# A change to a kernel

A Trainium2 kernel in Tile for eight cores. Each change is traced through the code before it is run; then its result is given, and at the end why.

## The inputs

From the reference program:

~~~python
D_MODEL = 1024
BATCH = 1
SEQ = 256
DEPTH = 2
CHUNK = 64
N_MIXERS = 2
N_HEADS_A = 16
HEAD_DIM_A = D_MODEL // N_HEADS_A
LEFT_CHUNKS = 8
BAND = (LEFT_CHUNKS + 1) * CHUNK
REL_CLIP = 128
N_HEADS_B = 16
HEAD_DIM_B = D_MODEL // N_HEADS_B
SB_BLOCK = 128
D_FF = 2816
ALPHA = (2.0 * DEPTH) ** 0.25
BETA = (8.0 * DEPTH) ** -0.25
LN_EPS = 1e-5
N_A_LAYERS = (DEPTH + N_MIXERS - 1) // N_MIXERS
N_B_LAYERS = DEPTH // N_MIXERS
kernel_name = "hybrid_chunked_relbias_stickbreaking_macaron_deepnorm"
_drawn_inputs = setup_float32
def setup_float32(seed: int = 0) -> dict:
    key = jax.random.key(0)
    ks = jax.random.split(key, 16)
    d_sc = D_MODEL ** -0.5
    f_sc = D_FF ** -0.5
    x = jax.random.normal(ks[0], (BATCH, SEQ, D_MODEL), jnp.float32)
    def qkv_weights(k, n):
        kq, kk, kv = jax.random.split(k, 3)
        wq = jax.random.normal(kq, (n, D_MODEL, D_MODEL), jnp.float32) * d_sc
        wk = jax.random.normal(kk, (n, D_MODEL, D_MODEL), jnp.float32) * d_sc
        wv = jax.random.normal(kv, (n, D_MODEL, D_MODEL), jnp.float32) * (d_sc * BETA)
        return jnp.concatenate([wq, wk, wv], axis=-1)
    w_qkv_a = qkv_weights(ks[1], N_A_LAYERS)
    w_o_a = jax.random.normal(ks[2], (N_A_LAYERS, D_MODEL, D_MODEL), jnp.float32) * (d_sc * BETA)
    rel_bias = jax.random.normal(ks[3], (2 * REL_CLIP + 1, N_HEADS_A), jnp.float32) * 0.5
    w_qkv_b = qkv_weights(ks[4], N_B_LAYERS)
    w_o_b = jax.random.normal(ks[5], (N_B_LAYERS, D_MODEL, D_MODEL), jnp.float32) * (d_sc * BETA)
    ffn_w_gate = jax.random.normal(ks[6], (DEPTH, 2, D_MODEL, D_FF), jnp.float32) * d_sc
    ffn_w_up = jax.random.normal(ks[7], (DEPTH, 2, D_MODEL, D_FF), jnp.float32) * d_sc
    ffn_w_down = jax.random.normal(ks[8], (DEPTH, 2, D_FF, D_MODEL), jnp.float32) * (f_sc * BETA)
    ln_g = 1.0 + 0.02 * jax.random.normal(ks[9], (DEPTH, 3, D_MODEL), jnp.float32)
    ln_b = 0.02 * jax.random.normal(ks[10], (DEPTH, 3, D_MODEL), jnp.float32)
    return {"x": x, "w_qkv_a": w_qkv_a, "w_o_a": w_o_a, "rel_bias": rel_bias,
            "w_qkv_b": w_qkv_b, "w_o_b": w_o_b, "ffn_w_gate": ffn_w_gate,
            "ffn_w_up": ffn_w_up, "ffn_w_down": ffn_w_down, "ln_g": ln_g, "ln_b": ln_b}
def setup_float32(seed=0):
    import zlib
    import numpy as np
    out = dict(_drawn_inputs(seed))
    spreads = {}
    factors = {'rel_bias': 4.443}
    for name, (base, spread) in spreads.items():
        noise = np.random.default_rng([zlib.crc32(name.encode()), seed]).standard_normal(out[name].shape)
        drawn = base * np.exp(spread * noise) if base else spread * noise
        out[name] = __import__('jax').numpy.asarray(drawn.astype(out[name].dtype))
    for name, factor in factors.items():
        out[name] = (out[name] * factor).astype(out[name].dtype)
    return out
def setup_inputs():
    return {k: jnp.asarray(v).astype(jnp.bfloat16) for k, v in setup_float32(0).items()}
~~~

## The kernel

This version passes the check below.

~~~python
import concourse.bass as bass
from concourse import mybir
BF = mybir.dt.bfloat16
F32 = mybir.dt.float32
AF = mybir.ActivationFunctionType
ALU = mybir.AluOpType
AX = mybir.AxisListType
R8 = ("core_a", "core_b", "hbm")
D, S, DFF = 1024, 256, 2816
DT = D // 128
HALF = 128
NS = {"f": [(0, 0, 512, 512), (1, 0, 256, 512), (1, 256, 256, 513)],
      "a": [(0, 0, 256, 512), (0, 256, 256, 513), (1, 0, 256, 512), (1, 256, 256, 513)]}
DX = 514
OWN = 16
FC = DFF // 8
FT = [0, 128, FC - 128]
ALPHA = 4.0 ** 0.25
EPS = 1e-5
NEG = -1.0e30
BIG = 1.0e18
def input_shard_spec():
    return {
        "w_o_a": (None, R8, None),
        "w_o_b": (None, R8, None),
        "rel_bias": (None, R8),
        "ffn_w_gate": (None, None, None, R8),
        "ffn_w_up": (None, None, None, R8),
        "ffn_w_down": (None, None, R8, None),
    }
def kernel(tc, ins, outs):
    nc = tc.nc
    x, out = ins["x"], outs[0]
    from contextlib import ExitStack
    with ExitStack() as ctx:
        const = ctx.enter_context(tc.sbuf_pool(name="const", bufs=1))
        wpool = ctx.enter_context(tc.sbuf_pool(name="weights", bufs=1))
        xch = ctx.enter_context(tc.sbuf_pool(name="xch", bufs=1))
        sb = ctx.enter_context(tc.sbuf_pool(name="sb", bufs=2))
        pmm = ctx.enter_context(tc.psum_pool(name="pmm", bufs=4))
        pdn = ctx.enter_context(tc.psum_pool(name="pdn", bufs=2))
        pln = ctx.enter_context(tc.psum_pool(name="pln", bufs=2))
        pid = nc.sync.partition_id()
        xt = const.tile([128, 2, D], BF, name="xt")
        xo = const.tile([2 * OWN, D], BF, name="xo")
        gbt = const.tile([96, 128], BF, name="gbt")
        tb = const.tile([128, 2, 2], BF, name="tb")
        tb2 = const.tile([1, 2], BF, name="tb2")
        wg, wu, wd = {}, {}, {}
        for i in range(2):
            for j in range(2):
                wg[i, j] = wpool.tile([128, DT, FC], BF, name=f"wg{i}{j}")
                wu[i, j] = wpool.tile([128, DT, FC], BF, name=f"wu{i}{j}")
                wd[i, j] = wpool.tile([128, 3, D], BF, name=f"wd{i}{j}")
        wqkv = [wpool.tile([128, DT, 3, 128], BF, name=f"wqkv{i}") for i in range(2)]
        wo = [wpool.tile([128, 1, D], BF, name=f"wo{i}") for i in range(2)]
        def ld_gate(i, j, k0, k1):
            return nc.sync.dma_start(out=wg[i, j][:, k0:k1, :], in_=ins["ffn_w_gate"][i, j].rearrange("(k p) f -> p k f", p=128)[:, k0:k1, :])
        def ld_up(i, j, k0, k1):
            return nc.sync.dma_start(out=wu[i, j][:, k0:k1, :], in_=ins["ffn_w_up"][i, j].rearrange("(k p) f -> p k f", p=128)[:, k0:k1, :])
        def ld_down(i, j, part=None):
            src = ins["ffn_w_down"][i, j]
            r = []
            if part != 1:
                r.append(nc.sync.dma_start(out=wd[i, j][:, 0:2, :], in_=src[0:256, :].rearrange("(k p) d -> p k d", p=128)))
            if part != 0:
                r.append(nc.sync.dma_start(out=wd[i, j][32:128, 2, :], in_=src[256:352, :]))
            return tuple(r)
        def ld_qkv(i, c):
            w = ins["w_qkv_a" if i == 0 else "w_qkv_b"][0]
            return nc.sync.dma_start(
                out=wqkv[i][:, :, c, :],
                in_=w.rearrange("(k p) f -> p k f", p=128)[:, :, bass.ds(pid * 128 + c * D, 128)])
        def ld_wo(i):
            return nc.sync.dma_start(out=wo[i][:, 0, :], in_=ins["w_o_a" if i == 0 else "w_o_b"][0])
        nc.sync.dma_start(out=xt[:, 0, :], in_=x[0, 0:128, :])
        ld_gate(0, 0, 0, 4)
        ld_gate(0, 0, 4, 8)
        nc.sync.dma_start(out=xt[:, 1, :], in_=x[0, 128:256, :])
        ld_up(0, 0, 0, 4)
        ld_up(0, 0, 4, 8)
        nc.scalar.dma_start(out=tb[:], in_=ins["rel_bias"][0:256, :].rearrange("(c p) h -> p c h", p=128))
        nc.scalar.dma_start(out=tb2[:], in_=ins["rel_bias"][256:257, :])
        for h in range(2):
            nc.sync.dma_start(out=xo[h * OWN:(h + 1) * OWN, :], in_=x[0, bass.ds(pid * OWN + h * HALF, OWN), :])
        ld_down(0, 0)
        nc.sync.dma_start(out=gbt[0:48, :], in_=ins["ln_g"].rearrange("i j (k p) -> (i j k) p", p=128))
        nc.sync.dma_start(out=gbt[48:96, :], in_=ins["ln_b"].rearrange("i j (k p) -> (i j k) p", p=128))
        ident = const.tile([128, 128], BF, name="ident")
        nc.gpsimd.memset(ident[:], 0.0)
        nc.gpsimd.affine_select(out=ident[:], in_=ident[:], compare_op=ALU.not_equal, fill=1.0, base=0,
                                pattern=[[-1, 128]], channel_multiplier=1)
        antij = const.tile([128, 128], BF, name="antij")
        nc.gpsimd.memset(antij[:], 0.0)
        nc.gpsimd.affine_select(out=antij[:], in_=antij[:], compare_op=ALU.not_equal, fill=1.0, base=-127,
                                pattern=[[1, 128]], channel_multiplier=1)
        nc.scalar.preload_act_table_set("natural_log_exp_and_others")
        eps = const.tile([128, 1], F32, name="eps")
        negm = const.tile([128, 128], BF, name="negm")
        ones = const.tile([128, 128], BF, name="ones")
        one1 = const.tile([1, 128], BF, name="one1")
        identf = const.tile([32, 32], F32, name="identf")
        self_ = const.tile([128, OWN], F32, name="self")
        sel = const.tile([128, OWN], BF, name="sel")
        nsel8 = const.tile([128, DT, OWN], BF, name="nsel8")
        warm = const.tile([128, 512], BF, name="warm")
        ntri = const.tile([128, 128], F32, name="ntri")
        nones = const.tile([128, 128], F32, name="nones")
        nc.gpsimd.memset(nones[:], -1.0)
        nc.gpsimd.affine_select(out=ntri[:], in_=nones[:], compare_op=ALU.is_ge, fill=0.0, base=0,
                                pattern=[[-1, 128]], channel_multiplier=1)
        def constants():
            nc.vector.memset(warm[:], 0.0)
            nc.vector.memset(eps[:], EPS)
            nc.gpsimd.memset(wd[0, 0][0:32, 2, :], 0.0)
            nc.gpsimd.memset(negm[:], 0.0)
            nc.gpsimd.affine_select(out=negm[:], in_=negm[:], compare_op=ALU.is_gt, fill=NEG, base=0,
                                    pattern=[[-1, 128]], channel_multiplier=1)
            for ij in ((0, 1), (1, 0), (1, 1)):
                nc.gpsimd.memset(wd[ij][0:32, 2, :], 0.0)
            nc.vector.memset(ones[:], 1.0 / D)
            nc.vector.memset(one1[:], 1.0)
            nc.vector.tensor_copy(identf[:], ident[0:32, 0:32])
            nc.vector.tensor_reduce(out=self_[:], in_=ident[:].rearrange("p (r t) -> p t r", r=8), axis=AX.X, op=ALU.add)
            nc.vector.tensor_copy(sel[:], self_[:])
            nc.vector.tensor_scalar_mul(nsel8[:], self_[:].unsqueeze(1).to_broadcast([128, DT, OWN]), -1.0 / D)
        xT0 = [const.tile([128, DT, HALF], BF, name=f"xT0{h}") for h in range(2)]
        def load_xT(h):
            for n in range(2):
                tp = pdn.tile([128, 4, HALF], BF, name="tp", tag="dn")
                for k in range(4):
                    nc.tensor.transpose(tp[:, k, :], xt[:, h, (n * 4 + k) * 128:(n * 4 + k + 1) * 128], ident[:])
                (nc.scalar.copy if n else nc.vector.tensor_copy)(xT0[h][:, n * 4:(n + 1) * 4, :], tp[:])
        def warm_up(n):
            wp = pdn.tile([128, 512], F32, name="wp", tag="dn")
            for _ in range(n):
                nc.tensor.matmul(wp[:], warm[:, 0:128], warm[:], start=True, stop=True)
        gb = const.tile([128, 96], F32, name="gb")
        mbs = const.tile([128, 6], F32, name="mbs")
        bc = const.tile([128, 48], F32, name="bc")
        bbf = const.tile([128, 48], BF, name="bbf")
        def load_ln_consts():
            gp = pln.tile([128, 96], BF, name="gp", tag="ln")
            nc.tensor.transpose(gp[:], gbt[:], ident[0:96, 0:96])
            nc.vector.tensor_copy(gb[:], gp[:])
            nc.vector.tensor_copy(bbf[:], gb[:, 48:96])
        def setup_ln_consts():
            bp = pln.tile([128, 48], F32, name="bp", tag="ln")
            nc.tensor.matmul(bp[:], ones[:], bbf[:], start=True, stop=True)
            nc.vector.tensor_reduce(out=mbs[:], in_=bp[:].rearrange("p (l k) -> p l k", l=6), axis=AX.X, op=ALU.add)
            nc.vector.tensor_tensor(out=bc[:].rearrange("p (l k) -> p l k", l=6), in0=gb[:, 48:96].rearrange("p (l k) -> p l k", l=6),
                                    in1=mbs[:].unsqueeze(2).to_broadcast([128, 6, DT]), op=ALU.subtract)
            nc.vector.tensor_scalar_mul(bc[:], bc[:], ALPHA)
        ax = {}
        def setup_residual():
            xp = pln.tile([128, DT, 2 * OWN], BF, name="xp", tag="ln")
            for k in range(DT):
                nc.tensor.transpose(xp[:, k, :], xo[:, k * 128:(k + 1) * 128], ident[0:2 * OWN, 0:2 * OWN])
            xs = const.tile([128, DT, 2 * OWN], BF, name="xs")
            nc.vector.tensor_copy(xs[:], xp[:])
            mp = pln.tile([128, 2 * OWN], F32, name="mp", tag="ln")
            for k in range(DT):
                nc.tensor.matmul(mp[:], ones[:], xs[:, k, :], start=(k == 0), stop=(k == DT - 1))
            xc = const.tile([128, DT, 2 * OWN], F32, name="xc")
            nc.vector.tensor_tensor(out=xc[:], in0=xs[:], in1=mp[:].unsqueeze(1).to_broadcast([128, DT, 2 * OWN]), op=ALU.subtract)
            for h in range(2):
                ax[h] = sb.tile([128, DT, OWN], F32, name=f"ax{h}")
                nc.vector.tensor_scalar_mul(ax[h][:], xc[:, :, h * OWN:(h + 1) * OWN], ALPHA)
        scr = nc.dram_tensor("relscr", [2, 384], BF)
        biasF = const.tile([128, 2, 256], BF, name="biasF")
        def setup_bias():
            rp = pln.tile([2, 384], F32, name="rp", tag="ln")
            nc.tensor.matmul(rp[:, 256:384], tb[:, 0, :], antij[:], start=True, stop=True)
            nc.tensor.matmul(rp[:, 128:256], tb[:, 1, :], antij[:], start=True, stop=True)
            nc.tensor.matmul(rp[:, 0:128], tb2[:], one1[:], start=True, stop=True)
            rb = const.tile([2, 384], BF, name="rb")
            nc.vector.tensor_copy(rb[:], rp[:])
            nc.sync.dma_start(out=scr[:, :], in_=rb[:])
            ld_qkv(0, 0)
            for h in range(2):
                base = scr[h, :]
                src = bass.AP(tensor=base.tensor, offset=base.offset, ap=[[1, 128], [1, 256]])
                nc.sync.dma_start(out=biasF[:, h, :], in_=src)
        NL = 6
        plan = [("f", 0, 0), ("a", 0), ("f", 0, 1), ("f", 1, 0), ("a", 1), ("f", 1, 1)]
        recv = {(l, h): [xch.tile([128, DX], BF, name=f"recv{l}{h}{n}") for n in range(2)] for l in range(NL) for h in range(2)}
        full = {(l, h): [xch.tile([128, 8, DT // 2, OWN], BF, name=f"full{l}{h}{n}") for n in range(2)] for l in range(NL - 1) for h in range(2)}
        outf = {h: [xch.tile([128, D // 2], BF, name=f"outf{h}{n}") for n in range(2)] for h in range(2)}
        shared = [t[:] for p in list(recv.values()) + list(full.values()) + list(outf.values()) for t in p]
        cc = ctx.enter_context(tc.collective(replica_groups=[list(range(8))], shared_outs=shared, sems=8 * NL))
        sems = iter(cc.sems)
        pending = []
        def load_behind(ins):
            if ins is not None and pending:
                for f in pending.pop(0):
                    r = f()
                    for d in (r if isinstance(r, tuple) else (r,)):
                        tc.add_manual_dep(d.ins, ins.ins.name,
                                          mybir.DependencyInfo(mybir.DependencyClass.Sync, mybir.DependencyReason.DATA),
                                          reason="load behind exchange")
        def exchange(dst, src, behind, **kw):
            s = next(sems)
            inc = cc.remote_dma_broadcast_einops(dst, src, remote_sem=s, **kw)
            cc.wait_inc(s, inc, acquire=[dst], expected_ns=1600)
            load_behind(behind)
        def xk(l, h, k):
            if l == 0:
                return xT0[h][:, k, :].rearrange("p (r t) -> p r t", r=8)
            return full[l - 1, h][k // 4][:, :, k % 4, :]
        parts = {(n, h): [const.tile([128, DX], BF, name=f"part{n}{h}{q}") for q in range(2)] for n in range(2) for h in range(2)}
        for p in parts.values():
            nc.gpsimd.memset(p[0][:, DX - 1:DX], 0.0)
        def scatter(l, h, lhs_list, w, scale):
            nk = len(lhs_list)
            pieces = NS[plan[l][0]]
            for n, (q, c0, cw, ca) in enumerate(pieces):
                part = parts[l % 2, h][q]
                on_dve = n % 2 == 1
                ps = (pmm if on_dve else pdn).tile([128, cw], F32, name="dn", tag="mm" if on_dve else "dn")
                for kk, lhs in enumerate(lhs_list):
                    nc.tensor.matmul(ps[:], lhs, w[:, kk, q * 512 + c0:q * 512 + c0 + cw], start=(kk == 0), stop=(kk == nk - 1))
                acc = part[:, ca:ca + 1]
                with nc.allow_low_precision(reason="the engine sums in float32; the sums are rounded once, as the rows are"):
                    if on_dve:
                        done = nc.vector.tensor_scalar(part[:, c0:c0 + cw], ps[:], scale, None, op0=ALU.mult, op1=ALU.add, accum_out=acc)
                    else:
                        done = nc.scalar.activation(part[:, c0:c0 + cw], ps[:], AF.Copy, scale=scale, accum_out=acc)
                if q == 0 and pieces[n + 1][0] == 1:
                    exchange(recv[l, h][0][:], part[:], None, rearrange="R (S t) f -> S (R t) f")
                    yield
            exchange(recv[l, h][1][:], part[:], done, rearrange="R (S t) f -> S (R t) f")
        def ffn(l, h, i, j):
            hT = sb.tile([128, 3, HALF], BF, name="hT")
            sg = sb.tile([128, 3, HALF], F32, name="sg")
            def mm(t, w, f, n, k0=0, k1=DT):
                for k in range(k0, k1):
                    nc.tensor.matmul(t[:, n, :].rearrange("p (r t) -> p r t", r=8), w[i, j][:, k, FT[f]:FT[f] + 128], xk(l, h, k),
                                     start=(k == 0 and n == 0), stop=(k == DT - 1), skip_group_check=True)
            s01, s2 = sg[:, 0:2, :], sg[:, 2, :]
            g01 = pmm.tile([128, 2, HALF], F32, name="g01", tag="mm")
            mm(g01, wg, 0, 0, 0, 4)
            mm(g01, wg, 1, 1, 0, 4)
            yield
            mm(g01, wg, 0, 0, 4, 8)
            mm(g01, wg, 1, 1, 4, 8)
            nc.scalar.activation(s01, g01[:], AF.Exp, scale=-1.0)
            nc.vector.tensor_scalar_min(s01, s01, BIG)
            g2 = pmm.tile([128, 1, HALF], F32, name="g2", tag="mm")
            mm(g2, wg, 2, 0)
            nc.scalar.activation(s2, g2[:, 0, :], AF.Exp, scale=-1.0)
            nc.vector.tensor_scalar_min(s2, s2, BIG)
            yield
            nc.scalar.activation(s01, s01, AF.Ln, bias=1.0)
            nc.scalar.activation(s01, s01, AF.Exp, scale=-1.0)
            yield
            nc.scalar.activation(s2, s2, AF.Ln, bias=1.0)
            nc.scalar.activation(s2, s2, AF.Exp, scale=-1.0)
            nc.vector.tensor_tensor(out=s01, in0=s01, in1=g01[:], op=ALU.mult)
            yield
            up, utag = (pln, "ln") if l == 0 and h == 0 else (pmm, "mm")
            u01 = up.tile([128, 2, HALF], F32, name="u01", tag=utag)
            mm(u01, wu, 0, 0)
            mm(u01, wu, 1, 1)
            u2 = up.tile([128, 1, HALF], F32, name="u2", tag=utag)
            mm(u2, wu, 2, 0, 0, 2)
            nc.vector.tensor_tensor(out=hT[:, 0:2, :], in0=s01, in1=u01[:], op=ALU.mult)
            nc.vector.tensor_tensor(out=s2, in0=s2, in1=g2[:, 0, :], op=ALU.mult)
            yield
            mm(u2, wu, 2, 0, 2, 8)
            nc.vector.tensor_tensor(out=hT[:, 2, :], in0=s2, in1=u2[:, 0, :], op=ALU.mult)
            yield
            yield from scatter(l, h, [hT[:, f, :] for f in range(3)], wd[i, j], 0.5)
        kT = [const.tile([128, S], BF, name=f"kT{i}") for i in range(2)]
        vv = [const.tile([128, 2, 128], BF, name=f"vv{i}") for i in range(2)]
        qz = {}
        for h in range(2):
            for hd in range(2):
                qz[h, hd] = const.tile([128, HALF], BF, name=f"qz{h}{hd}")
                nc.gpsimd.memset(qz[h, hd][(1 - hd) * 64:(1 - hd) * 64 + 64, :], 0.0)
        def attn(l, h, i):
            proj = [pmm.tile([128, HALF], F32, name=f"proj{c}", tag="mm") for c in range(3)]
            kTh = kT[i][:, h * HALF:(h + 1) * HALF]
            vT = sb.tile([128, HALF], BF, name="vT")
            for c, k0 in ((0, 0), (1, 0), (0, 4), (1, 4), (2, 0), (2, 4)):
                for k in range(k0, k0 + 4):
                    nc.tensor.matmul(proj[c][:].rearrange("p (r t) -> p r t", r=8), wqkv[i][:, k, c, :], xk(l, h, k),
                                     start=(k == 0), stop=(k == DT - 1))
                if k0 == 0:
                    continue
                if c == 0:
                    for hd in range(2):
                        r = slice(hd * 64, hd * 64 + 64)
                        nc.scalar.activation(qz[h, hd][r, :], proj[0][r, :], AF.Copy, scale=0.125)
                else:
                    nc.vector.tensor_copy(kTh if c == 1 else vT[:], proj[c][:])
            nb = h + 1
            nk = HALF * nb
            ss, es = [], []
            for hd in range(2):
                s = pmm.tile([128, 256], F32, name=f"s{hd}", tag="mm")
                ss.append(s)
                if i == 0:
                    nc.tensor.matmul(s[:, 0:nk], antij[:], biasF[:, hd, 256 - nk:256], start=True, stop=False)
                    nc.tensor.matmul(s[:, 0:nk], qz[h, hd][:], kT[i][:, 0:nk], start=False, stop=True)
                else:
                    for b in range(nb):
                        sl = s[:, b * 128:(b + 1) * 128]
                        if b == h:
                            nc.tensor.matmul(sl, negm[:], ident[:], start=(b == 0), stop=False, skip_group_check=True)
                        nc.tensor.matmul(sl, kT[i][:, b * 128:(b + 1) * 128], qz[h, hd][:], start=(b == 0 and b != h), stop=True, skip_group_check=True)
            PT = [sb.tile([128, 2, HALF], BF, name=f"PT{hd}") for hd in range(2)]
            if i == 0:
                P = [sb.tile([128, 256], BF, name=f"P{hd}") for hd in range(2)]
                nm = [sb.tile([128, 1], F32, name=f"nm{hd}") for hd in range(2)]
                sm = [sb.tile([128, 1], F32, name=f"sm{hd}") for hd in range(2)]
                for hd in range(2):
                    nc.vector.tensor_reduce(out=nm[hd][:], in_=ss[hd][:, 0:nk], axis=AX.X, op=ALU.max, negate=True)
                for hd in range(2):
                    nc.scalar.activation(P[hd][:, 0:nk], ss[hd][:, 0:nk], AF.Exp, bias=nm[hd][:], accum_out=sm[hd][:])
            else:
                es = [sb.tile([128, 256], F32, name=f"e{hd}") for hd in range(2)]
                for hd in range(2):
                    nc.scalar.activation(es[hd][:, 0:nk], ss[hd][:, 0:nk], AF.Exp)
                    nc.vector.tensor_scalar_min(es[hd][:, 0:nk], es[hd][:, 0:nk], BIG)
                for hd in range(2):
                    nc.scalar.activation(es[hd][:, 0:nk], es[hd][:, 0:nk], AF.Ln, bias=1.0)
            yield
            vp = pmm.tile([128, HALF], BF, name="vp", tag="mm")
            nc.tensor.transpose(vp[:], vT[:], ident[:])
            warm_up(2)
            for hd in range(2):
                if i == 0:
                    nc.vector.reciprocal(sm[hd][:], sm[hd][:])
                    nc.vector.tensor_scalar_mul(P[hd][:, 0:nk], P[hd][:, 0:nk], sm[hd][:])
                else:
                    nc.vector.tensor_tensor(out=es[hd][:, 0:nk], in0=es[hd][:, 0:nk], in1=ss[hd][:, 0:nk], op=ALU.max)
            nc.scalar.copy(vv[i][:, h, :], vp[:])
            yield
            if i == 0:
                for hd in range(2):
                    pt = pmm.tile([128, 2, HALF], BF, name="pt", tag="mm")
                    for b in range(nb):
                        nc.tensor.transpose(pt[:, b, :], P[hd][:, b * 128:(b + 1) * 128], ident[:])
                    if hd == 0:
                        nc.vector.tensor_copy(PT[hd][:, 0:nb, :], pt[:, 0:nb, :])
                    else:
                        nc.scalar.copy(PT[hd][:, 0:nb, :], pt[:, 0:nb, :])
            else:
                for hd in range(2):
                    for b in range(nb):
                        for c in range(b, nb):
                            nc.tensor.matmul(ss[hd][:, b * 128:(b + 1) * 128], ntri[:] if c == b else nones[:], es[hd][:, c * 128:(c + 1) * 128],
                                             start=False, stop=(c == nb - 1), skip_group_check=True)
                    nc.scalar.activation(PT[hd][:, 0:nb, :], ss[hd][:, 0:nk].rearrange("p (b q) -> p b q", b=nb), AF.Exp)
            yield
            oT_ps = pmm.tile([128, HALF], F32, name="oT", tag="mm")
            oT = sb.tile([128, HALF], BF, name="oTs")
            for hd in range(2):
                hp = slice(hd * 64, hd * 64 + 64)
                for b in range(nb):
                    nc.tensor.matmul(oT_ps[hp, :], vv[i][:, b, hp], PT[hd][:, b, :], start=(b == 0), stop=(b == nb - 1))
            nc.vector.tensor_copy(oT[:], oT_ps[:])
            warm_up(1)
            yield
            yield from scatter(l, h, [oT[:]], wo[i], 1.0)
        def bcast_dt(ap):
            return ap.unsqueeze(1).to_broadcast([128, DT, OWN])
        def bcast_t(ap):
            return ap.unsqueeze(2).to_broadcast([128, DT, OWN])
        def norm(l, h):
            i, j = divmod(l, 3)
            last = l == NL - 1
            ga = gb[:, l * 8:(l + 1) * 8]
            be = gb[:, 48 + l * 8:48 + (l + 1) * 8]
            lnp = pln.tile([128, DT + 2, OWN], F32, name="lnp", tag="ln")
            yp = lnp[:, 0:DT, :]
            for k in range(DT):
                q, c = divmod(k, 4)
                nc.tensor.matmul(yp[:, k, :], recv[l, h][q][:, c * 128:(c + 1) * 128], sel[:], start=(k == 0), stop=False, skip_group_check=True)
            pieces = NS[plan[l][0]]
            for n, (q, _, _, ca) in enumerate(pieces):
                nc.tensor.matmul(yp, recv[l, h][q][:, ca:ca + 1].to_broadcast([128, 128]), nsel8[:], start=False, stop=(n == len(pieces) - 1),
                                 skip_group_check=True)
            z = sb.tile([128, DT, OWN], F32, name="z")
            nc.vector.tensor_tensor(out=z[:], in0=yp, in1=ax[h][:], op=ALU.add)
            zsq = sb.tile([128, DT, OWN], BF, name="zsq")
            nc.scalar.activation(zsq[:], z[:], AF.Square)
            zg = sb.tile([128, DT, OWN], F32, name="zg")
            nc.gpsimd.tensor_tensor(out=zg[:], in0=z[:], in1=bcast_t(ga), op=ALU.mult)
            yield
            st = lnp[:, DT:DT + 2, :]
            for k in range(DT):
                nc.tensor.matmul(st[:, 0, :], ones[:], zsq[:, k, :], start=(k == 0), stop=(k == DT - 1))
            rstd = sb.tile([128, OWN], F32, name="rstd")
            lv = sb.tile([128, OWN], F32, name="lv")
            nc.scalar.activation(lv[:], st[:, 0, :], AF.Ln, bias=eps[:])
            nc.scalar.activation(rstd[:], lv[:], AF.Exp, scale=-0.5)
            yield
            t = sb.tile([128, DT, OWN], F32, name="t")
            xb = sb.tile([128, DT, OWN], BF, name="xb")
            hv = [slice(0, DT // 2), slice(DT // 2, DT)]
            for v in hv:
                nc.vector.tensor_tensor(out=t[:, v, :], in0=zg[:, v, :], in1=bcast_dt(rstd[:])[:, v, :], op=ALU.mult)
            for n, v in enumerate(hv):
                nc.vector.tensor_tensor(out=xb[:, v, :], in0=t[:, v, :], in1=bcast_t(be)[:, v, :], op=ALU.add)
                if not last:
                    exchange(full[l, h][n][:], xb[:, v, :], None, repeat="R p k t -> S p R k t")
            if last:
                yield
                xr = sb.tile([OWN, D], BF, name="xr")
                for n in range(2):
                    c = slice(n * 512, (n + 1) * 512)
                    op = pln.tile([OWN, 512], BF, name="op", tag="ln")
                    for k in range(4):
                        nc.tensor.transpose(op[:, k * 128:(k + 1) * 128], xb[:, n * 4 + k, :], ident[:])
                    (nc.scalar.copy if n else nc.vector.tensor_copy)(xr[:, c], op[:])
                    exchange(outf[h][n][:], xr[:, c], None, repeat="R t f -> S (R t) f")
                for n in range(2):
                    nc.sync.dma_start(out=out[0, h * HALF:(h + 1) * HALF, n * 512:(n + 1) * 512], in_=outf[h][n][:])
                return
            zb = sb.tile([128, DT, OWN], BF, name="zb")
            nc.scalar.copy(zb[:], zg[:])
            yield
            sg = st[:, 1, :]
            for k in range(DT):
                nc.tensor.matmul(sg, ones[:], zb[:, k, :], start=(k == 0), stop=(k == DT - 1))
            yield
            t1 = sb.tile([128, DT, OWN], F32, name="t1")
            nc.vector.tensor_tensor(out=t1[:], in0=zg[:], in1=bcast_dt(sg), op=ALU.subtract)
            nc.vector.tensor_tensor(out=t1[:], in0=t1[:], in1=bcast_dt(rstd[:]), op=ALU.mult)
            ax[h] = sb.tile([128, DT, OWN], F32, name=f"ax{h}")
            nc.vector.scalar_tensor_tensor(out=ax[h][:], in0=t1[:], scalar=ALPHA, in1=bcast_t(bc[:, l * 8:(l + 1) * 8]),
                                           op0=ALU.mult, op1=ALU.add)
        pending.extend([
            [lambda: ld_qkv(0, 1), lambda: ld_qkv(0, 2)],
            [lambda: ld_wo(0), lambda: ld_gate(0, 1, 0, 8)],
            [lambda: ld_up(0, 1, 0, 8), lambda: ld_down(0, 1, 0)],
            [lambda: ld_down(0, 1, 1), lambda: ld_gate(1, 0, 0, 8)],
            [lambda: ld_up(1, 0, 0, 8)],
            [lambda: ld_down(1, 0), lambda: ld_qkv(1, 0)],
            [lambda: ld_qkv(1, 1), lambda: ld_qkv(1, 2)],
            [lambda: ld_wo(1), lambda: ld_gate(1, 1, 0, 8)],
            [lambda: ld_up(1, 1, 0, 8), lambda: ld_down(1, 1, 0)],
            [lambda: ld_down(1, 1, 1)],
        ])
        def stage(l, h):
            st = plan[l]
            return ffn(l, h, st[1], st[2]) if st[0] == "f" else attn(l, h, st[1])
        def step(g):
            if g is not None:
                next(g, None)
        with tc.manual_schedule(engines={mybir.EngineType.PE, mybir.EngineType.Activation, mybir.EngineType.DVE}):
            constants()
            warm_up(5)
            load_xT(0)
            setup_bias()
            a, b = stage(0, 0), stage(0, 1)
            step(a)
            step(a)
            load_xT(1)
            for _ in range(2):
                step(a)
            step(b)
            step(b)
            for _ in range(2):
                step(a)
            for _ in range(2):
                step(b)
            setup_residual()
            step(a)
            step(a)
            load_ln_consts()
            def stages():
                for l in range(NL):
                    for h in range(2):
                        if (l, h) == (0, 0):
                            continue
                        yield l, h, b if (l, h) == (0, 1) else stage(l, h)
            other = norm(0, 0)
            first = True
            todo = list(stages())
            early = False
            for idx, (l, h, cur) in enumerate(todo):
                kind = plan[l][0]
                if first:
                    seq = "c n l c n n c n c n"
                elif kind == "f":
                    seq = "c c c n c c n c n c n c n"
                    if early:
                        seq = seq[1:]
                    if (l, h) == (NL - 1, 1):
                        seq = "c c c n c c n c n c c n"
                else:
                    seq = "c n c n c n c n c c n"
                    if h == 1:
                        seq = "c n c n c n c e n c c n"
                early = False
                for ch in seq:
                    if ch == "c":
                        step(cur)
                    elif ch == "n":
                        step(other)
                    elif ch == "l":
                        setup_ln_consts()
                    elif ch == "e":
                        step(todo[idx + 1][2])
                        early = True
                first = False
                other = norm(l, h)
                if (l, h) == (0, 1):
                    nc.vector.memset(biasF[64:128, :, 192:256], NEG)
            for _ in range(6):
                step(other)
~~~

## The check

Each version is built for the chip and then run in the instruction-level simulator with its race detector on. The run must end, and the outputs must be finite and agree with the reference within bounds. A version can fail by a data race, a semaphore race, a deadlock, NaN or inf, wrong values, a read of memory that it has not written, or a refusal by the build. The simulator fills memory that was never written with NaN and refuses most reads of bytes that still belong to an earlier tile. Tile gives a tile its slot at its first write; tiles of one tag take their slots in the order in which the code first writes them, while other ready work may be reordered; a deadlock over slots is found when the kernel is built. The race detector takes semaphore waits and drains, with what follows from them, as order. Queue order serves between TensorE's matmuls and transposes, except in the row-tile case below; on another engine it does not order a compute instruction's write after an earlier compute instruction's read, whatever the distance. It also counts as data races, when nothing orders them, two engines on one PSUM bank and 32-partition quadrant, reads included; two matmuls from different row tiles of one tiling mode into one bank and quadrant; and two Pool instructions in which different Q7 cores both read or both write the same 16 partitions, the cores being counted from each operand's start partition. A wait on an engine's compute instruction covers its earlier compute instructions. Most reads of SBUF or PSUM bytes last written under another tensor's name are refused, padding included.

## Change 1, to the kernel above

~~~diff
--- before.py
+++ after.py
@@ -232,42 +232,67 @@
         def ffn(l, h, i, j):
             hT = sb.tile([128, 3, HALF], BF, name="hT")
             sg = sb.tile([128, 3, HALF], F32, name="sg")
-            def mm(t, w, f, n, k0=0, k1=DT):
+            def mm(t, w, f, k0=0, k1=DT):
                 for k in range(k0, k1):
-                    nc.tensor.matmul(t[:, n, :].rearrange("p (r t) -> p r t", r=8), w[i, j][:, k, FT[f]:FT[f] + 128], xk(l, h, k),
-                                     start=(k == 0 and n == 0), stop=(k == DT - 1), skip_group_check=True)
-            s01, s2 = sg[:, 0:2, :], sg[:, 2, :]
-            g01 = pmm.tile([128, 2, HALF], F32, name="g01", tag="mm")
-            mm(g01, wg, 0, 0, 0, 4)
-            mm(g01, wg, 1, 1, 0, 4)
-            yield
-            mm(g01, wg, 0, 0, 4, 8)
-            mm(g01, wg, 1, 1, 4, 8)
-            nc.scalar.activation(s01, g01[:], AF.Exp, scale=-1.0)
-            nc.vector.tensor_scalar_min(s01, s01, BIG)
-            g2 = pmm.tile([128, 1, HALF], F32, name="g2", tag="mm")
-            mm(g2, wg, 2, 0)
-            nc.scalar.activation(s2, g2[:, 0, :], AF.Exp, scale=-1.0)
-            nc.vector.tensor_scalar_min(s2, s2, BIG)
-            yield
-            nc.scalar.activation(s01, s01, AF.Ln, bias=1.0)
-            nc.scalar.activation(s01, s01, AF.Exp, scale=-1.0)
-            yield
-            nc.scalar.activation(s2, s2, AF.Ln, bias=1.0)
-            nc.scalar.activation(s2, s2, AF.Exp, scale=-1.0)
-            nc.vector.tensor_tensor(out=s01, in0=s01, in1=g01[:], op=ALU.mult)
-            yield
-            up, utag = (pln, "ln") if l == 0 and h == 0 else (pmm, "mm")
-            u01 = up.tile([128, 2, HALF], F32, name="u01", tag=utag)
-            mm(u01, wu, 0, 0)
-            mm(u01, wu, 1, 1)
-            u2 = up.tile([128, 1, HALF], F32, name="u2", tag=utag)
-            mm(u2, wu, 2, 0, 0, 2)
-            nc.vector.tensor_tensor(out=hT[:, 0:2, :], in0=s01, in1=u01[:], op=ALU.mult)
-            nc.vector.tensor_tensor(out=s2, in0=s2, in1=g2[:, 0, :], op=ALU.mult)
-            yield
-            mm(u2, wu, 2, 0, 2, 8)
-            nc.vector.tensor_tensor(out=hT[:, 2, :], in0=s2, in1=u2[:, 0, :], op=ALU.mult)
+                    nc.tensor.matmul(t[:].rearrange("p (r t) -> p r t", r=8), w[i, j][:, k, FT[f]:FT[f] + 128], xk(l, h, k),
+                                     start=(k == 0), stop=(k == DT - 1))
+            def act(f, src, func, **kw):
+                nc.scalar.activation(sg[:, f, :], src, func, **kw)
+            def lnp1(f):
+                act(f, sg[:, f, :], AF.Ln, bias=1.0)
+            def expn(f, src=None):
+                act(f, sg[:, f, :] if src is None else src, AF.Exp, scale=-1.0)
+            def clamp(f):
+                nc.vector.tensor_scalar_min(sg[:, f, :], sg[:, f, :], BIG)
+            def gmul(f):
+                nc.vector.tensor_tensor(out=sg[:, f, :], in0=sg[:, f, :], in1=g[f][:], op=ALU.mult)
+            def umul(f):
+                nc.vector.tensor_tensor(out=hT[:, f, :], in0=sg[:, f, :], in1=u[f][:], op=ALU.mult)
+            g, u = [], []
+            for f in range(3):
+                gp, gtag = (pln, "ln") if (l, h) == (0, 1) and f > 0 else (pmm, "mm")
+                g.append(gp.tile([128, HALF], F32, name=f"g{f}", tag=gtag))
+            mm(g[0], wg, 0, 0, 4)
+            mm(g[1], wg, 1, 0, 4)
+            yield
+            mm(g[0], wg, 0, 4, 8)
+            expn(0, g[0][:])
+            clamp(0)
+            mm(g[1], wg, 1, 4, 8)
+            expn(1, g[1][:])
+            clamp(1)
+            lnp1(0)
+            mm(g[2], wg, 2)
+            expn(2, g[2][:])
+            clamp(2)
+            lnp1(1)
+            expn(0)
+            lnp1(2)
+            yield
+            expn(1)
+            expn(2)
+            gmul(0)
+            hold = (l, h) == (0, 1)
+            if hold:
+                gmul(1)
+                gmul(2)
+            yield
+            for f in range(2):
+                u.append(pmm.tile([128, HALF], F32, name=f"u{f}", tag="mm"))
+            mm(u[0], wu, 0)
+            umul(0)
+            if not hold:
+                gmul(1)
+            yield
+            mm(u[1], wu, 1)
+            u.append(pmm.tile([128, HALF], F32, name="u2", tag="mm"))
+            mm(u[2], wu, 2, 0, 2)
+            if not hold:
+                gmul(2)
+            umul(1)
+            yield
+            mm(u[2], wu, 2, 2, 8)
+            umul(2)
             yield
             yield from scatter(l, h, [hT[:, f, :] for f in range(3)], wd[i, j], 0.5)
         kT = [const.tile([128, S], BF, name=f"kT{i}") for i in range(2)]
@@ -458,14 +483,12 @@
             step(a)
             step(a)
             load_xT(1)
-            for _ in range(2):
+            step(a)
+            step(b)
+            step(b)
+            for _ in range(3):
                 step(a)
             step(b)
-            step(b)
-            for _ in range(2):
-                step(a)
-            for _ in range(2):
-                step(b)
             setup_residual()
             step(a)
             step(a)
@@ -479,21 +502,25 @@
             other = norm(0, 0)
             first = True
             todo = list(stages())
+            def i_late(l):
+                return plan[l] == ("a", 1)
             early = False
             for idx, (l, h, cur) in enumerate(todo):
                 kind = plan[l][0]
                 if first:
-                    seq = "c n l c n n c n c n"
-                elif kind == "f":
-                    seq = "c c c n c c n c n c n c n"
+                    seq = "c c n l c n n c n c n"
+                elif (l, h) == (NL - 1, 1):
+                    seq = "c c n c c c n c n c c n"
+                elif kind == "f" and h == 0 and plan[l - 1][0] == "a":
+                    seq = "c c c c n c n c n c n c n"
                     if early:
                         seq = seq[1:]
-                    if (l, h) == (NL - 1, 1):
-                        seq = "c c c n c c n c n c c n"
+                elif kind == "f":
+                    seq = "c c n c c c n c n c n c n"
+                elif h == 1 and i_late(l):
+                    seq = "c n c n c n c e n c c n"
                 else:
                     seq = "c n c n c n c n c c n"
-                    if h == 1:
-                        seq = "c n c n c n c e n c c n"
                 early = False
                 for ch in seq:
                     if ch == "c":
~~~

### Trace

1. Hunk by hunk.
- `ffn`: the pair tile `g01` and `g2` become three `[128, HALF]` F32 tiles `g0..g2`. They have tag "mm", except that (0,1) puts f=1,2 in `pln` tag "ln". `u01`/`u2` become `u0..u2`, all "mm". `mm` loses index `n` and `skip_group_check`. The activations on `sg` and the DVE multiplies run per slice f, and `hold` moves two multiplies earlier for (0,1).
- Prologue: the order of `step(a)`/`step(b)` changes. b now gets three steps (it had four), and a still gets eight.
- Loop: `i_late` is new, the sequence strings of the first stage and of the `ffn` stages are new, and "e" is kept only after ("a",1).

2. Do the steps of `ffn` still match the strings? Yields follow the first gate halves, `lnp1(2)`, the `gmul` block, the `u0` block, `umul(1)`, `umul(2)`, and one sits inside `scatter` (pieces "f": q 0 then 1, so the exchange and yield come at n=0). That is seven yields, eight steps S1..S8.
- (0,0): two, one, then three, then two. Eight.
- (0,1): S1, S2, S3 in the prologue, and "c c n l c n n c n c n" has five c. Eight.
- "c c c c n c n c n c n c n": eight c, five n. After the early step `seq[1:]` leaves seven, and one was taken by "e".
- "c c n c c c n c n c n c n": eight c, five n.
- (5,1) "c c n c c c n c n c c n": eight c, four n. Here `other` is norm(5,0), whose last branch has three yields and a return, so four steps.
- Attention has six steps (four yields plus the one in scatter). "c n c n c n c n c c n" has six c, and so does the "e" form, each with five n. A non-last norm has four yields, so five steps.
No generator is cut short, and no step is dropped.

3. Are the three gate tiles one too many for the four "mm" slots in the prologue? By first writes:
- a S1, S2: g0, g1, g2 take three slots. a S3: `gmul(0)` is the last reader of g0.
- b S1: g0b takes the fourth slot; g1b goes to "ln". b S2: g2b goes to "ln".
- a S4: u0 needs a slot, and a's g0 was freed by the S3 multiply, which stands earlier in DVE order. Live: g1, g2, g0b, u0. `umul(0)` frees u0 and `gmul(1)` frees g1.
- a S5: u1 and u2 take those two. Live: g2, g0b, u1, u2, exactly four. No fifth is written before `gmul(2)` and `umul(1)`.
- b S3 with `hold` frees g0b, g1b and g2b.
Each first write finds a slot whose last reader is earlier in program order, so no engine must pass an instruction queued behind it.

4. Does "ln", with two slots, jam? The order is rp, g1b, g2b, xp, mp, gp, lnp, bp. rp is read by `tensor_copy(rb...)` in `setup_bias`. g1b and g2b fill both slots until b S3. `setup_residual()` follows that `step(b)`, so xp and mp wait only for earlier DVE multiplies. This is the reason for `hold`: were those multiplies left in S4 and S5, xp would precede them. At "n l", lnp is live and bp takes the other slot, with gp already copied. Closed by `if hold: gmul(1); gmul(2)` in S3.

5. Steady state in "mm". S2: three gates. S4: g1, g2, u0. S5: g2, u1, u2. Norm uses only "ln", and `warm_up` only "dn". At "e" during (4,1), two gate tiles are live (one before the change). Attention S4's `oT_ps` has been copied, and ss, vp and proj were last read in S3 or before. The coming scatter writes its n=1 and n=3 pieces to "mm" in turn, at most four with both unread. When (5,0) then writes g2, the scatter pieces have their DVE readers earlier. No stall that cannot end.

6. Do the three in-order engines wait in a circle inside S2? PE: g0, g1, g2. ACT: exp 0, exp 1, ln 0, exp 2, ln 1, exp 0, ln 2. DVE: clamp 0, 1, 2. ACT's ln 0 needs clamp 0, which needs ACT's first exp; every edge points backwards in program order. Across a and b: a's `umul(0)` stands after b's clamps on DVE, and those need PE's b S2, which PE issues before a's u0. No cycle.

7. Values per slice. f=0: exp(-g), min, Ln(1+e), Exp(-), times g in S3, times u0 in S4. f=1: the second Exp in S3, `gmul(1)` in S4, or S3 for `hold`, before `umul(1)` in S5. f=2: `gmul(2)` in S5 or S3, before `umul(2)` in S6. Each multiply occurs exactly once, as `if not hold` excludes the repeat. All of `hT[:, 0..2, :]` is written before scatter reads it. The closures read `g` and `u` lists bound before the first call.

8. Accumulation flags. Formerly two groups shared a bank with one start; now each tile has a padded bank and `start=(k == 0)`. The Trainium skill's PSUM page says a first matmul clears the bits of its whole bank in the quadrants written. Can g1's start, issued while g0 is open, wipe g0? They are different tiles, hence different banks, as are u1 and u2. Closed by `g.append(gp.tile(...))` per f. k = 0..3 then 4..8 covers every term, as does 0..2 then 2..8.

9. PSUM conflicts: ACT's exp of g0 and DVE's `gmul(0)` read one bank. `gmul(0)` consumes `sg[:, 0, :]`, which ACT wrote later than that exp, so the read is behind it. PE's u0 has its own bank. Both multiplies take one PSUM and one SBUF input, which VectorE may.

10. Data arriving for moved reads. b S1 reads `xT0[1]`, and `load_xT(1)` precedes it. "e" reads full[4,0] first half, which norm(4,0) sends in its third n, before "e". (2,0) reads full[1,0], sent during (1,1). (2,1) and (5,1) begin after the third n of the preceding string. norm(0,0) uses `gb` from `load_ln_consts()`, before the loop; `bc` from "l" precedes the last n.

11. Exchanges: the two per scatter and two per norm are unchanged in number, each has its own `next(sems)`, and every core runs the same order. `pending` is still popped once per scatter. sb tags: `sg` and `hT` have two slots, and at most a and b of layer 0 overlap in writing; the early step writes neither.

12. Forecast: nothing met a failure. The riskiest new access is the placing of g1b and g2b in the two "ln" slots just before xp, closed by the held multiplies in b's S3 ahead of `setup_residual()`. The next riskiest, four live "mm" tiles in a S5, is exact but enough. The version should pass.

Verdict before the run: it passes the check (chance of passing: 90 in 100).

### Result

The version passed the check.

## Why change 1 passed

A near version deadlocked:

~~~text
concourse.bass_interp.DeadlockException: Deadlock detected!
Tile xp_432 (needed by I-433, InstMatmult from kernel.py::158) is waiting for a slot of tag 'ln' of pool 'pln' (bufs=2); all of that tag's slots are held by g1_361, g2_362.
If the tiles on a line above must be live at the same time, raise bufs= for their tag or give some of them another tag.
Core 0, ins I-434, InstMatmult from kernel.py::158 deadlocked waiting for instruction I-433, InstMatmult from kernel.py::158 to start in instruction I-434
Core 0, ins I-435, InstMatmult from kernel.py::158 deadlocked waiting for instruction I-433, InstMatmult from kernel.py::158 to start in instruction I-435
[cut]
~~~

From that version to this one:

~~~diff
--- before.py
+++ after.py
@@ -273,4 +273,8 @@
             expn(2)
             gmul(0)
+            hold = (l, h) == (0, 1)
+            if hold:
+                gmul(1)
+                gmul(2)
             yield
             for f in range(2):
@@ -278,10 +282,12 @@
             mm(u[0], wu, 0)
             umul(0)
-            gmul(1)
+            if not hold:
+                gmul(1)
             yield
             mm(u[1], wu, 1)
             u.append(pmm.tile([128, HALF], F32, name="u2", tag="mm"))
             mm(u[2], wu, 2, 0, 2)
-            gmul(2)
+            if not hold:
+                gmul(2)
             umul(1)
             yield
~~~

The tightest place is tag "ln" of `pln` (`bufs=2`). In layer 0, half 1, `g1` takes one slot in the first `step(b)` and `g2` the other in the second, and the next first write of that tag is `xp` in `setup_residual()`. A slot is free only after its tile's last reader, here `gmul(1)` and `gmul(2)`.

The near version placed them in steps four and five, which the loop runs after `setup_residual()`. `manual_schedule` fixes the order on PE and DVE. So PE held `xp` back for a slot, while on DVE `nc.vector.tensor_copy(xs[:], xp[:])` stood ahead of the multiplies that would free one. That circle is read from the code; the message prints its first part: `xp_432` waits for tag 'ln', "held by g1_361, g2_362", with I-434 and I-435 behind I-433.

Now `hold` puts both multiplies in step three, the third `step(b)`, which stands before `setup_residual()`. Their inputs (the gate matmuls, the second `Exp`) come earlier still. `if not hold` keeps each multiply single.

The deciding rule, two slots held until the last reader with engine order fixed, comes from the code and the message.

On a chip. No chip run of this version is shown, and a pass in the simulator leaves that open.

The trace in hindsight. Step 4 decided it: it named the two slots, the next tile `xp`, and the failure that the near version shows.

Step 8 is false in "k = 0..3 then 4..8" and "0..2 then 2..8": the ranges give 4..7, and 0..1 then 2..7. All eight terms are still covered.

Step 11 is false in "popped once per scatter": there are 12 scatters and `pending` has 10 entries, so the last two pop nothing.

Neither slip touches the verdict. Recounted as right: eight `ffn` steps per half, three of them for b in the prologue, and four live "mm" tiles in a's fifth step. The pass settles the doubts on those four slots, and on the "ln" slots for `mp`, `gp`, `lnp` and `bp`.

To carry over. When a change moves tiles to a two-slot tag under a fixed engine order, find the next first write of that tag and, where both slots are held, check that the last reader of at least one held tile stands before it in program order.
